# A change to a kernel

A Trainium2 kernel in Tile. Each change is traced through the code before it is run; then its result is given, and at the end why.

## The inputs

From the reference program:

~~~python
D_MODEL = 1024
BATCH = 1
SEQ = 256
DEPTH = 2
N_MIXERS = 2
N_NSA_LAYERS = (DEPTH + 1) // 2
N_DIFF_LAYERS = DEPTH // 2
HEAD_DIM = 64
ROPE_DIM = HEAD_DIM // 4
ROPE_THETA = 500000.0
NSA_HEADS = D_MODEL // HEAD_DIM
NSA_GROUPS = 4
NSA_HPG = NSA_HEADS // NSA_GROUPS
CMP_BLOCK = 32
CMP_STRIDE = 16
CMP_HIDDEN = 2 * HEAD_DIM
SEL_BLOCK = 64
SEL_TOPK = 16
WINDOW = 512
NSA_Q_CHUNK = 64
NSA_Q_W = NSA_HEADS * HEAD_DIM
NSA_KV_W = NSA_GROUPS * HEAD_DIM
NSA_IN = NSA_Q_W + 6 * NSA_KV_W + 3 * NSA_HEADS
DIFF_HEADS = D_MODEL // (2 * HEAD_DIM)
DIFF_V_DIM = 2 * HEAD_DIM
DIFF_W = DIFF_HEADS * 2 * HEAD_DIM
DIFF_IN = 3 * DIFF_W
ATT_BLOCK = 128
D_FF = 4 * D_MODEL
EPS = 1e-6
NEG_INF = -1e30
SEL_FORCE = 1e6
kernel_name = "hybrid_nsa_diffattn_adaln_trunk"
~~~

The reference program's inputs, by name, type and shape:

~~~text
x: float32 [1, 256, 1024]
c: float32 [1, 1024]
positions: int32 [1, 256]
ln_mix_g: float32 [2, 1024]
ln_mlp_g: float32 [2, 1024]
w_ada: float32 [2, 1024, 6144]
b_ada: float32 [2, 6144]
w_mlp_in: float32 [2, 1024, 4096]
w_mlp_out: float32 [2, 4096, 1024]
nsa_w_in: float32 [1, 1024, 2608]
nsa_b_gate: float32 [1, 48]
nsa_q_gain: float32 [1, 64]
nsa_k_gain: float32 [1, 3, 64]
nsa_pe_k: float32 [1, 32, 64]
nsa_w_ck1: float32 [1, 2048, 128]
nsa_w_ck2: float32 [1, 128, 64]
nsa_pe_v: float32 [1, 32, 64]
nsa_w_cv1: float32 [1, 2048, 128]
nsa_w_cv2: float32 [1, 128, 64]
nsa_w_out: float32 [1, 1024, 1024]
diff_w_in: float32 [1, 1024, 3072]
diff_q_gain: float32 [1, 64]
diff_k_gain: float32 [1, 64]
diff_lq1: float32 [1, 64]
diff_lk1: float32 [1, 64]
diff_lq2: float32 [1, 64]
diff_lk2: float32 [1, 64]
diff_subln_g: float32 [1, 128]
diff_w_out: float32 [1, 1024, 1024]
~~~

## The kernel

This version passes the check below.

~~~python
import math
from contextlib import ExitStack
import concourse.bass as bass
import concourse.tile as tile
from concourse import mybir
from concourse._compat import with_exitstack
F32 = mybir.dt.float32
F32R = mybir.dt.float32r
I32 = mybir.dt.int32
AF = mybir.ActivationFunctionType
ALU = mybir.AluOpType
AX = mybir.AxisListType
PSUM = bass.MemoryType.PSUM
P = 128
D = 1024
KT = D // P
S = 256
DFF = 4096
EPS = 1e-6
NEG = -1e30
LAM_INIT = 0.8 - 0.6 * math.exp(-0.3 * 1)
RND = 12582912.0
INV2PI = 0.15915494309189535
PI2 = (6.28125, 0.0019350051879882812, 3.0199157663446334e-07)
HALF_PI = 1.5707963267948966
@with_exitstack
def body(ctx: ExitStack, tc: tile.TileContext, a):
    nc = tc.nc
    vec, act, pool, pe = nc.vector, nc.scalar, nc.gpsimd, nc.tensor
    cp = ctx.enter_context(tc.tile_pool(name="cp", bufs=1))
    wp = ctx.enter_context(tc.tile_pool(name="wp", bufs=1))
    tp = ctx.enter_context(tc.tile_pool(name="tp", bufs=1))
    ap_ = ctx.enter_context(tc.tile_pool(name="ap", bufs=1))
    sp = ctx.enter_context(tc.tile_pool(name="sp", bufs=1))
    pp = ctx.enter_context(tc.tile_pool(name="pp", bufs=1, space=PSUM))
    def bank(tag="tr"):
        return pp.tile([P, 512], F32, name=tag, tag=tag, bufs={"acc": 4, "sc": 2, "tr": 2}[tag])
    def tmp():
        return tp.tile([P, 1024], F32, name="t", tag="t", bufs=4)
    def q4():
        return ap_.tile([P, 4, S], F32, name="q4", tag="q4", bufs=3)
    def z4():
        return ap_.tile([P, 4, S], F32R, name="z4", tag="z4", bufs=4)
    def small(shape, name, bufs=3, dt=F32):
        return sp.tile(shape, dt, name=name, tag=name, bufs=bufs)
    def split(h, l, src):
        act.copy(h, src)
        vec.tensor_tensor(l, src, h.bitcast(F32), op=ALU.subtract)
    def mm3(out, x, w, start, stop):
        pe.matmul(out, x[0], w[0], start=start, stop=False, skip_group_check=True)
        pe.matmul(out, x[0], w[1], start=False, stop=False, skip_group_check=True)
        pe.matmul(out, x[1], w[0], start=False, stop=stop, skip_group_check=True)
    RAW, LOOK = 4, 3
    items, units = [], []
    pos = {"dma": 0, "unit": 0, "use": 0}
    deferred = []
    def k4(r):
        return r.rearrange("p (k n) -> p k n", k=4)
    def plan(srcs, n):
        it = {"src": srcs, "n": n}
        items.append(it)
        ids = []
        for c in range(0, n, 1024):
            ids.append(len(units))
            units.append((len(items) - 1, "w", c, min(n, c + 1024)))
        return ids
    def plan_ada(l, c0, w, fin):
        kk = 2048 // w
        st = {"w": w}
        for k in range(0, KT, kk):
            src = a["w_ada"][l, k * P : (k + kk) * P, c0 : c0 + w].rearrange("(k p) n -> p k n", p=P)
            items.append({"src": [(lambda r, kk=kk: r.rearrange("p (k n) -> p k n", k=kk), src)], "n": 2048})
            for j in range(kk):
                units.append((len(items) - 1, "a", st, k + j, j * w, fin if k + j == KT - 1 else None))
    def plan_ada_pe(srcs, fin):
        for kh in range(2):
            items.append({"src": srcs(kh), "n": 2048})
        units.append((len(items) - 2, "p", fin))
    def plan_first(j):
        def srcs(kh):
            return [((lambda r, e=e: k4(r)[:, :, 256 * e : 256 * e + 256]),
                     a["w_ada"][0, 512 * kh : 512 * kh + 512, c0 : c0 + 256].rearrange("(k p) n -> p k n", p=P))
                    for e, c0 in enumerate((256 * j, D + 256 * j))]
        def fin(acc):
            cs = ada_cols(acc, 4)
            set_shift(0, 0, 2 * j, cs[:, 0:2])
            set_scale(0, 0, 2 * j, cs[:, 2:4])
        plan_ada_pe(srcs, fin)
    done = {}
    def issue(n):
        while pos["dma"] < min(len(items), n):
            it = items[pos["dma"]]
            pos["dma"] += 1
            it["raw"] = wp.tile([P, 2048], F32, name="wr", tag="wr", bufs=RAW)
            for f, src in it["src"]:
                nc.sync.dma_start(f(it["raw"]), src)
    def do_unit():
        u = pos["unit"]
        pos["unit"] += 1
        i = units[u][0]
        issue(i + RAW)
        r = items[i]["raw"]
        if units[u][1] == "w":
            _, _, c, e = units[u]
            h = wp.tile([P, 1024], F32R, name="wh", tag="wh", bufs=LOOK + 1)[:, 0 : e - c]
            l = wp.tile([P, 1024], F32R, name="wl", tag="wl", bufs=LOOK + 1)[:, 0 : e - c]
            split(h, l, r[:, c:e])
            done[u] = (h, l)
        elif units[u][1] == "p":
            fin = units[u][2]
            ps = bank()
            for k in (4, 5, 6, 7, 0, 1, 2, 3):
                c = k % 4
                pe.matmul(ps[32 * c : 32 * c + 32, :], condz[:, k], k4(items[i + k // 4]["raw"])[:, c], start=k >= 4,
                          stop=k < 4, skip_group_check=True, tile_position=(0, 32 * c))
            acc = tp.tile([P, 1024], F32, name="acc", tag="acc", bufs=2)[:, 0:512]
            act.copy(acc, ps)
            fin(acc)
        else:
            _, _, st, k, c, fin = units[u]
            w = st["w"]
            if k == 0:
                st["acc"] = tp.tile([P, 1024], F32, name="acc", tag="acc", bufs=2)[:, 0:w]
                vec.tensor_scalar(st["acc"], r[:, c : c + w], cond[:, 0:1], None, op0=ALU.mult)
            else:
                vec.scalar_tensor_tensor(st["acc"], r[:, c : c + w], cond[:, k : k + 1], st["acc"], op0=ALU.mult,
                                         op1=ALU.add)
            if fin is not None:
                fin(st["acc"])
    def run_deferred(force=False):
        while deferred and (force or deferred[0][0] <= pos["use"]):
            deferred.pop(0)[1]()
    def use(u):
        pos["use"] += 1
        ahead = 0
        for v in range(u, len(units)):
            if units[v][1] == "w":
                ahead += 1
                if ahead > LOOK - 1:
                    break
            while pos["unit"] <= v:
                do_unit()
        run_deferred()
        h, l = done.pop(u)
        return lambda c, w: (h[:, c : c + w], l[:, c : c + w])
    def weave(side, fill):
        for n in side:
            for _ in range(n or 0):
                next(fill, None)
        for _ in fill:
            pass
    def chain(*gens):
        for g in gens:
            yield from g
    ident = cp.tile([P, P], F32, name="ident")
    consts = cp.tile([P, 384 + 8 + 34], F32, name="consts")
    stage = [small([P, 512], "qn", 2) for _ in range(2)]
    c_rows = stage[0][0:8, 0:P]
    posi = stage[0][0:2, P : 2 * P].bitcast(I32)
    posf = stage[0][0:2, 2 * P : 3 * P]
    brows = stage[1][:, 0:P]
    NR = 44
    rows = stage[1][0:NR, P : 2 * P]
    nc.scalar.dma_start(c_rows, a["c"].rearrange("o (k p) -> (o k) p", p=P))
    nc.sync.dma_start(ident, a["consts"][:, 0:128])
    xt = cp.tile([P, 2, D], F32, name="xt")
    xv = a["x"].rearrange("o (t p) d -> p (o t) d", p=P)
    for t in range(2):
        nc.sync.dma_start(xt[:, t], xv[:, t])
    for r0, n, src in ((0, 96, a["b_ada"].rearrange("l (j p) -> (l j) p", p=P)),
                       (96, 16, a["ln_mix_g"].rearrange("l (k p) -> (l k) p", p=P)),
                       (112, 16, a["ln_mlp_g"].rearrange("l (k p) -> (l k) p", p=P))):
        nc.sync.dma_start(brows[r0 : r0 + n, :], src)
    nc.scalar.dma_start(posi, a["positions"].rearrange("o (t p) -> (o t) p", p=P))
    nc.scalar.dma_start(consts, a["consts"][:, 128:])
    cmask = consts[:, 0:256]
    bdones = consts[:, 256:384]
    invf = consts[:, 384:392]
    mcmp = consts[:, 392:424].rearrange("p (t c) -> p t c", t=2)
    rowm = consts[:, 424:426]
    onesP = cp.tile([P, P], F32, name="onesP")
    vec.memset(onesP, 1.0)
    kz = ap_.tile([P, 8, 2, S], F32, name="kz", tag="kz")
    vt = ap_.tile([P, 2, D], F32, name="vt", tag="vt")
    def rsqrt_mean(ss, w, shape, name):
        m, r, t = (small(shape, name + c) for c in "mrt")
        vec.tensor_scalar(m, ss, 1.0 / w, EPS, op0=ALU.mult, op1=ALU.add)
        act.activation(t, m, AF.Ln)
        act.activation(r, t, AF.Exp, scale=-0.5)
        vec.tensor_tensor(t, r, r, op=ALU.mult)
        vec.tensor_tensor(t, t, m, op=ALU.mult)
        vec.tensor_scalar(t, t, -0.5, 1.5, op0=ALU.mult, op1=ALU.add)
        vec.tensor_tensor(r, r, t, op=ALU.mult)
        return r
    vec.tensor_copy(posf, posi)
    cps = bank()
    pe.transpose(cps[:, 0:2], posf, ident[0:2, 0:2])
    pe.transpose(cps[:, 2:10], c_rows, ident[0:8, 0:8])
    pcol = small([P, 2], "pcol", 1)
    vec.tensor_copy(pcol, cps[:, 0:2])
    ccol = small([P, 8], "ccol", 1)
    vec.tensor_copy(ccol, cps[:, 2:10])
    ang = small([P, 2, 8], "ang", 1)
    for t in range(2):
        vec.tensor_scalar(ang[:, t], invf, pcol[:, t : t + 1], None, op0=ALU.mult)
    kk = small([P, 2, 8], "kk", 1)
    vec.tensor_scalar(kk, ang, INV2PI, RND, op0=ALU.mult, op1=ALU.add)
    vec.tensor_scalar(kk, kk, RND, None, op0=ALU.subtract)
    for c in PI2:
        vec.scalar_tensor_tensor(ang, kk, -c, ang, op0=ALU.mult, op1=ALU.add)
    aab = small([P, 2, 8], "aab", 1)
    vec.tensor_scalar(aab, ang, -1.0, None, op0=ALU.mult)
    vec.tensor_tensor(aab, aab, ang, op=ALU.max)
    vec.tensor_scalar(aab, aab, -1.0, HALF_PI, op0=ALU.mult, op1=ALU.add)
    trig = small([P, 2, 2, 8], "trig", 1)
    act.activation(trig[:, 0], aab, AF.Sin)
    sin_i = act.activation(trig[:, 1], ang, AF.Sin)
    ctx.enter_context(tc.issue_after(sin_i.ins))
    ld_i = act.preload_act_table_set("natural_log_exp_and_others")
    ctx.enter_context(tc.issue_after(ld_i.ins))
    cex = small([P, 8], "cex", 1)
    act.activation(cex, ccol, AF.Exp, scale=-1.0)
    vec.tensor_scalar(cex, cex, 1.0, None, op0=ALU.add)
    vec.reciprocal(cex, cex)
    cond = cp.tile([P, 8], F32, name="cond")
    vec.tensor_tensor(cond, ccol, cex, op=ALU.mult)
    condz = cp.tile([P, 8, 32], F32, name="condz")
    vec.memset(condz, 0.0)
    vec.tensor_copy(condz[:, :, 0], cond)
    modA, modB = {}, {}
    for l in range(2):
        for m in range(2):
            modA[l, m] = cp.tile([P, 8], F32, name=f"mA{l}{m}")
            modB[l, m] = cp.tile([P, 8], F32, name=f"mB{l}{m}")
    gates_row = {}
    def ada_cols(acc, n):
        bk = bank().rearrange("p (b c) -> p b c", c=64)
        for b in range(n):
            pe.matmul(bk[:, b], acc[:, b * P : (b + 1) * P], onesP[:, 0:64], start=True, stop=True)
        return bk[:, 0:n, 0]
    def set_shift(l, m, k0, cs):
        n = cs.shape[1]
        b0 = 48 * l + 24 * m + k0
        vec.tensor_tensor(modB[l, m][:, k0 : k0 + n], cs, bcol[:, b0 : b0 + n], op=ALU.add)
    def set_scale(l, m, k0, cs):
        n = cs.shape[1]
        b0 = 48 * l + 24 * m + 8 + k0
        c0 = 96 + 16 * m + 8 * l + k0
        A = modA[l, m][:, k0 : k0 + n]
        vec.tensor_tensor(A, cs, bcol[:, b0 : b0 + n], op=ALU.add)
        vec.scalar_tensor_tensor(A, A, 1.0, bcol[:, c0 : c0 + n], op0=ALU.add, op1=ALU.mult)
    def fin_shift(l, m):
        return lambda acc: set_shift(l, m, 0, ada_cols(acc, 8))
    def fin_scale(l, m):
        return lambda acc: set_scale(l, m, 0, ada_cols(acc, 8))
    def gate_bias(l, m):
        g = cp.tile([P, D], F32, name="g", tag="g", bufs=1)
        c0 = (2 + 3 * m) * D
        nc.gpsimd.dma_start(g, a["b_ada"][l : l + 1, c0 : c0 + D].to_broadcast([P, D]))
        return g
    def gate_half(g, n, acc):
        bk = bank()
        pe.matmul(bk, onesP, acc, start=True, stop=True)
        ns = slice(n * 512, (n + 1) * 512)
        vec.tensor_tensor(g[:, ns], bk, g[:, ns], op=ALU.add)
    def fin_gate(l, m):
        def f(acc):
            g = gate_bias(l, m)
            for n in range(2):
                gate_half(g, n, acc[:, n * 512 : (n + 1) * 512])
            gates_row[l, m] = g
        return f
    def plan_part_pe(l, m, j):
        g = {}
        def srcs(n):
            c0 = (3 * m + j) * D + 512 * n
            return lambda kh: [(k4, a["w_ada"][l, 512 * kh : 512 * kh + 512, c0 : c0 + 512]
                                .rearrange("(k p) n -> p k n", p=P))]
        def fin(n):
            def f(acc):
                if j < 2:
                    (set_shift, set_scale)[j](l, m, 4 * n, ada_cols(acc, 4))
                    return
                if n == 0:
                    g[0] = gate_bias(l, m)
                gate_half(g[0], n, acc)
                gates_row[l, m] = g[0]
            return f
        for n in range(2):
            plan_ada_pe(srcs(n), fin(n))
    def plan_part(l, m, j):
        fin = (fin_shift(l, m), fin_scale(l, m), fin_gate(l, m))[j]
        plan_ada(l, (3 * m + j) * D, 1024, fin)
    w_in = a["nsa_w_in"].rearrange("o (k p) n -> p (o k) n", p=P)
    w_dif = a["diff_w_in"].rearrange("o (k p) n -> p (o k) n", p=P)
    w_no = a["nsa_w_out"].rearrange("o (f h i d) n -> (o f) h d i n", f=2, h=2, i=4)
    w_do = a["diff_w_out"].rearrange("o (f i p) n -> p (o f) i n", f=2, i=4)
    def plan_rows(src3, c0):
        return [u for kh in range(2) for u in plan([(k4, src3[:, 4 * kh : 4 * kh + 4, c0 : c0 + 512])], 2048)]
    def plan_nsa_out(f, n):
        return plan([((lambda r, h=h: k4(r[64 * h : 64 * h + 64])), w_no[f, h, :, :, n * 512 : (n + 1) * 512])
                     for h in range(2)], 2048)
    def plan_diff_out(f, n):
        return plan([(k4, w_do[:, f, :, n * 512 : (n + 1) * 512])], 2048)
    U = {}
    for j in range(4):
        plan_first(j)
        for k in (2 * j, 2 * j + 1):
            U["kv", k] = plan([(lambda r: r[:, 0:1584], w_in[:, k, 1024:2608])], 1584)
    U["q", 0] = plan_rows(w_in, 0)
    U["q", 1] = plan_rows(w_in, 512)
    plan_part_pe(0, 0, 2)
    U["o", 0] = plan_nsa_out(0, 0) + plan_nsa_out(0, 1)
    plan_part_pe(0, 1, 0)
    plan_part_pe(0, 1, 1)
    U["o", 1] = plan_nsa_out(1, 0) + plan_nsa_out(1, 1)
    def plan_mlp(l, extra):
        w1 = a["w_mlp_in"][l].rearrange("(k p) n -> p k n", p=P)
        w2 = a["w_mlp_out"][l].rearrange("(f p) n -> p f n", p=P)
        NB = DFF // 512
        def up(b):
            for f2 in range(2):
                c0 = b * 512 + f2 * 256
                U["up", l, b, f2] = plan([(lambda r: r.rearrange("p (k n) -> p k n", k=8), w1[:, :, c0 : c0 + 256])],
                                         2048)
        def down(b):
            for n in range(2):
                U["dn", l, b, n] = plan([(k4, w2[:, 4 * b : 4 * b + 4, n * 512 : (n + 1) * 512])], 2048)
        up(0)
        for b in range(1, NB):
            up(b)
            if extra:
                plan_part(*extra.pop(0))
            down(b - 1)
        down(NB - 1)
    plan_mlp(0, [(0, 1, 2), (1, 0, 0), (1, 0, 1), (1, 1, 0)])
    for j, nm in enumerate(("k", "q", "v", "k", "q", "v")):
        U["d" + nm, j // 3] = plan_rows(w_dif, {"q": 0, "k": 1024, "v": 2048}[nm] + 512 * (j // 3))
    U["do", 0] = plan_diff_out(0, 0) + plan_diff_out(0, 1)
    plan_part(1, 0, 2)
    plan_part(1, 1, 1)
    U["do", 1] = plan_diff_out(1, 0) + plan_diff_out(1, 1)
    plan_mlp(1, [(1, 1, 2)])
    def norm_rows(t):
        xh = tmp()
        ss = small([P, 1], "lnss")
        act.activation(xh, xt[:, t], AF.Square, accum_out=ss)
        r = rsqrt_mean(ss, D, [P, 1], "ln")
        act.mul(xh, xt[:, t], r)
        return xh
    bcol = cp.tile([P, P], F32, name="bcol")
    cps = bank()
    pe.transpose(cps[:, 0:P], brows, ident)
    vec.tensor_copy(bcol, cps[:, 0:P])
    hh = ap_.tile([P, KT, S], F32R, name="hh", tag="hh")
    hl = ap_.tile([P, KT, S], F32R, name="hl", tag="hl")
    hf4 = [tmp().rearrange("p (k s) -> p k s", k=4) for _ in range(2)]
    for t in range(2):
        xh = norm_rows(t)
        for q in range(2):
            bk = bank()
            for j in range(4):
                k = 4 * q + j
                pe.transpose(bk[:, j * P : (j + 1) * P], xh[:, k * P : (k + 1) * P], ident)
            act.copy(hf4[q][:, :, t * P : (t + 1) * P], bk.rearrange("p (j s) -> p j s", j=4))
    issue(RAW)
    vec.memset(rows, 0.0)
    for r0, n, src in (
        (0, 16, a["nsa_pe_k"].rearrange("o (m r) d -> (o m) (r d)", r=2)),
        (16, 16, a["nsa_pe_v"].rearrange("o (m r) d -> (o m) (r d)", r=2)),
        (32, 1, a["diff_subln_g"]),
    ):
        nc.gpsimd.dma_start(rows[r0 : r0 + n, :], src)
    for r0, n, src in ((33, 1, a["nsa_q_gain"]), (34, 3, a["nsa_k_gain"].rearrange("o j d -> (o j) d")),
                       (37, 1, a["diff_q_gain"]), (38, 1, a["diff_k_gain"])):
        nc.gpsimd.dma_start(rows[r0 : r0 + n, :].rearrange("p (h d) -> p h d", h=2),
                            src[:, None, :].to_broadcast([n, 2, 64]))
    nc.gpsimd.dma_start(rows[39:40, 0:48], a["nsa_b_gate"])
    for j, n in enumerate(("diff_lq1", "diff_lq2", "diff_lk1", "diff_lk2")):
        nc.gpsimd.dma_start(rows[40 + j : 41 + j, 0:64], a[n])
    b_kc, b_vc, b_ks = bank("acc"), bank("acc"), bank("acc")
    b_m = [bank("acc"), bank("sc")]
    b_v = [bank("sc"), bank("tr")]
    for k in range(KT):
        if k % 2 == 0:
            while pos["unit"] < U["kv", k][0]:
                do_unit()
            run_deferred(True)
        hk = hf4[k // 4][:, k % 4]
        act.activation(hk, hk, AF.Identity, scale=modA[0, 0][:, k : k + 1], bias=modB[0, 0][:, k : k + 1])
        split(hh[:, k], hl[:, k], hk)
        while pos["unit"] <= U["kv", k][1]:
            do_unit()
        wu = [done.pop(u) for u in U["kv", k]]
        def w_(c, n):
            return tuple(z[:, c % 1024 : c % 1024 + n] for z in wu[c // 1024])
        st, sp_ = k == 0, k == KT - 1
        x_ = hh[:, k], hl[:, k]
        for bk, c0 in ((b_kc, 0), (b_vc, 256)):
            for m in range(2):
                mm3(bk[:, m * S : (m + 1) * S], w_(c0 + m * P, P), x_, st and m == 0, sp_)
        for t in range(2):
            ts = slice(t * P, (t + 1) * P)
            x_ = hh[:, k, ts], hl[:, k, ts]
            mm3(b_ks[:, t * 256 : t * 256 + 256], x_, w_(512, 256), st and t == 0, sp_)
            mm3(b_m[t][:, 0:256], x_, w_(768, 256), st, sp_)
            mm3(b_m[t][:, 256:512], x_, w_(1024, 256), False, sp_)
            mm3(b_v[t][:, 0:304], x_, w_(1280, 304), st, sp_)
    cols = cp.tile([P, NR], F32, name="cols")
    cps = bank()
    pe.transpose(cps[:, 0:NR], rows, ident[0:NR, 0:NR])
    vec.tensor_copy(cols, cps[:, 0:NR])
    gps = bank()
    for j, r in enumerate((33, 35, 36, 37, 38, 39)):
        n = 48 if r == 39 else 16
        pe.matmul(gps[:, 16 * j : 16 * j + n], ident[0:NR, r : r + 1].to_broadcast([NR, P]), rows[:, 0:n],
                  start=True, stop=True)
    gbg = cp.tile([P, 128], F32, name="gbg")
    vec.tensor_copy(gbg, gps[:, 0:128])
    gr = gbg[:, 0:80].rearrange("p (j d) -> p j d", j=5)
    bg = gbg[:, 80:128]
    pe2 = (cols[:, 0:16], cols[:, 16:32])
    gq_full, gk0 = cols[:, 33:34], cols[:, 34:35]
    subg = small([P, 1], "subg", 1)
    vec.tensor_scalar(subg, cols[:, 32:33], 1.0 - LAM_INIT, None, op0=ALU.mult)
    grot = cp.tile([P, 5], F32, name="grot")
    for j, cidx in enumerate((33, 35, 36, 37, 38)):
        vec.tensor_copy(grot[:, j : j + 1], cols[:, cidx : cidx + 1])
    vec.memset(grot[0:16, :], 1.0)
    vec.memset(grot[64:80, :], 1.0)
    csg = cp.tile([P, 5, 2, 2, 2, 8], F32, name="csg")
    for j in range(5):
        for cs in range(2):
            for t in range(2):
                vec.tensor_tensor(csg[:, j, cs, t], trig[:, cs, t][:, None, :].to_broadcast([P, 2, 8]),
                                  gr[:, j].rearrange("p (r f) -> p r f", r=2), op=ALU.mult)
    lp = small([64, 2], "lp", 1)
    vec.tensor_tensor(lp, cols[0:64, 40:42], cols[0:64, 42:44], op=ALU.mult)
    lps = bank()
    pe.matmul(lps[:, 0:2], onesP[0:64, :], lp, start=True, stop=True)
    le = small([P, 2], "le", 1)
    act.activation(le, lps[:, 0:2], AF.Exp)
    nlam = cp.tile([P, 1], F32, name="nlam")
    vec.tensor_tensor(nlam, le[:, 0:1], le[:, 1:2], op=ALU.subtract)
    vec.tensor_scalar(nlam, nlam, LAM_INIT, -1.0, op0=ALU.add, op1=ALU.mult)
    def rope(q, j, t, nh):
        q2 = q[:, :, 0:16].rearrange("p h (r f) -> p h r f", r=2)
        A = small([P, 8, 2, 8], "ropeA", 1)[:, 0:nh]
        B = small([P, 8, 2, 8], "ropeB", 1)[:, 0:nh]
        for o, cs in ((A, 0), (B, 1)):
            vec.tensor_tensor(o, q2, csg[:, j, cs, t][:, None, :, :].to_broadcast([P, nh, 2, 8]), op=ALU.mult)
        vec.tensor_tensor(q[:, :, 0:8], A[:, :, 0], B[:, :, 1], op=ALU.subtract)
        vec.tensor_tensor(q[:, :, 8:16], A[:, :, 1], B[:, :, 0], op=ALU.add)
    def head_norms(blocks, j, nh, finish, perm=False, plain=None, fill=1):
        n = nh * 64
        rs, qs = [], []
        for b in blocks:
            sq = tmp()[:, 0:n]
            act.activation(sq, b, AF.Square)
            ss = small([P, 8], "hns")[:, 0:nh]
            vec.reduce_sum(ss, sq.rearrange("p (h d) -> p h d", d=64), axis=AX.X)
            rs.append(rsqrt_mean(ss, 64, [P, nh], f"hn{nh}"))
        yield fill
        for b, r in zip(blocks, rs):
            q = small([P, 512], "qn", 2)[:, 0:n]
            qh, src = (z.rearrange("p (h d) -> p h d", d=64) for z in (q, b))
            if perm:
                for h in range(2):
                    vec.tensor_tensor(qh.rearrange("p (i h) d -> p h i d", h=2)[:, h], src[:, 4 * h : 4 * h + 4],
                                      r[:, 4 * h : 4 * h + 4, None].to_broadcast([P, 4, 64]), op=ALU.mult)
            else:
                vec.tensor_tensor(qh, src, r[:, :, None].to_broadcast([P, nh, 64]), op=ALU.mult)
            qs.append(q)
        yield fill
        if plain is not None:
            for t, q in enumerate(qs):
                bk = bank()
                for i in range(n // P):
                    pe.transpose(bk[:, i * P : (i + 1) * P], q[:, i * P : (i + 1) * P], ident)
                plain(t, bk)
        for t, q in enumerate(qs):
            rope(q.rearrange("p (h d) -> p h d", d=64), j, t, nh)
        yield fill
        for t, q in enumerate(qs):
            bk = bank()
            for i in range(n // P):
                pe.transpose(bk[:, i * P : (i + 1) * P], q[:, i * P : (i + 1) * P], ident)
            finish(t, bk)
    def to_kz(j, h0, nh):
        def f(t, bk):
            for ab in range(2):
                ps_ = slice(64 * ab, 64 * ab + 64)
                vec.tensor_scalar(kz[ps_, h0 : h0 + nh, ab, t * P : (t + 1) * P],
                                  bk[ps_, 0 : nh * P].rearrange("p (g s) -> p g s", g=nh), grot[ps_, j : j + 1], None,
                                  op0=ALU.mult)
        return f
    def to_q4(dst, gain):
        def f(t, bk):
            act.activation(dst[:, :, t * P : (t + 1) * P], bk.rearrange("p (i s) -> p i s", i=4), AF.Copy, scale=gain)
        return f
    def proj_rows(us):
        bks = [bank("acc") for _ in range(2)]
        def steps():
            for e, u in enumerate(us):
                w = use(u)
                for k2 in range(2):
                    k = 2 * e + k2
                    for t in range(2):
                        ts = slice(t * P, (t + 1) * P)
                        mm3(bks[t], (hh[:, k, ts], hl[:, k, ts]), w(k2 * 512, 512), k == 0, k == KT - 1)
                yield
        return bks, steps()
    vcp = vt[:, :, 512:1024].rearrange("p t (g i d) -> p t g i d", g=2, i=4)
    gates = cp.tile([P, 2, 16, 3], F32, name="gates")
    gcmp = cp.tile([P, 2, 16], F32, name="gcmp")
    kcbd = cp.tile([P, 2, 2, 16], F32, name="kcbd")
    pool.memset(kz, 0.0)
    pool.memset(kcbd, 0.0)
    kc2 = []
    for bk in (b_kc, b_vc):
        c2 = tmp()[:, 0:512].rearrange("p (g j) -> p g j", g=4)
        for gp in range(2):
            for h in range(2):
                for par in range(2):
                    src = bk[64 * h : 64 * h + 64, gp * S : gp * S + S].rearrange("p (j r) -> p r j", r=2)[:, par]
                    (act.copy if par else vec.tensor_copy)(c2[64 * par : 64 * par + 64, 2 * gp + h], src)
        kc2.append(c2)
    for br in range(2):
        for t in range(2):
            vps = b_m[t][:, 0:256] if br == 0 else b_v[t][:, 0:256]
            act.copy(vt[:, t, 256 * br : 256 * br + 256], vps)
    def kv_post():
        yield from head_norms([b_ks[:, 0:256], b_ks[:, 256:512]], 1, 4, to_kz(1, 0, 2))
        yield from head_norms([b_m[0][:, 256:512], b_m[1][:, 256:512]], 2, 4, to_kz(2, 2, 2))
        for t in range(2):
            gz = small([P, 48], "gz", 2)
            vec.tensor_tensor(gz, b_v[t][:, 256:304], bg, op=ALU.add)
            act.activation(gz, gz, AF.Exp, scale=-1.0)
            vec.tensor_scalar(gz, gz, 1.0, None, op0=ALU.add)
            vec.reciprocal(gates[:, t].rearrange("p h j -> p (h j)"), gz)
            vec.tensor_scalar(gcmp[:, t], gates[:, t, :, 0], rowm[:, t : t + 1], None, op0=ALU.mult)
        yield 0
    def compress():
        hid, w2 = [], []
        hbs = []
        for kv, w1n, w2n in ((0, "nsa_w_ck1", "nsa_w_ck2"), (1, "nsa_w_cv1", "nsa_w_cv2")):
            z = tmp()[:, 0:960].rearrange("p (m g c) -> p m g c", m=16, g=4)
            for mh in range(2):
                for g in range(4):
                    vec.tensor_tensor(z[:, 8 * mh : 8 * mh + 8, g],
                                      kc2[kv][:, g, 8 * mh : 8 * mh + 120].rearrange("p (c m) -> p m c", m=8),
                                      pe2[kv][:, 8 * mh : 8 * mh + 8][:, :, None].to_broadcast([P, 8, 15]), op=ALU.add)
            hb = bank()
            for m in range(16):
                pe.matmul(hb[:, 0:60], w1c[2 * kv + m // 8][:, m % 8], z[:, m].rearrange("p g c -> p (g c)"), start=m == 0, stop=m == 15)
            hbs.append(hb)
            yield 0
        for kv in range(2):
            hb = hbs[kv]
            he = small([P, 60], "he", 2)
            act.activation(he, hb[:, 0:60], AF.Exp, scale=-1.0)
            vec.tensor_scalar(he, he, 1.0, None, op0=ALU.add)
            vec.reciprocal(he, he)
            hd = small([P, 4, 15], "hid", 2)
            vec.tensor_tensor(hd.rearrange("p g c -> p (g c)"), hb[:, 0:60], he, op=ALU.mult)
            hid.append(hd)
        yield 1
        kb = bank()
        for h in range(2):
            pe.matmul(kb[64 * h : 64 * h + 64, 0:30], w2c[0], hid[0].rearrange("p (gp h) c -> p h gp c", h=2)[:, h],
                      start=True, stop=True)
        sq = small([P, 30], "csq", 1)
        act.activation(sq, kb[:, 0:30], AF.Square)
        hp = [tmp() for _ in range(2)]
        for gp in range(2):
            pool.memset(hp[gp], 0.0)
            for g2 in range(2):
                for i in range(4):
                    o0 = (4 * g2 + i) * P + 32 * i + 16 * g2
                    vec.tensor_copy(hp[gp][:, o0 : o0 + 15], hid[1][:, 2 * gp + g2])
        yield 1
        sb = bank()
        pe.matmul(sb[:, 0:30], bdones, sq, start=True, stop=True)
        rr = rsqrt_mean(sb[:, 0:30], 64, [P, 30], "cr")
        for h in range(2):
            ps_ = slice(64 * h, 64 * h + 64)
            vec.scalar_tensor_tensor(kcbd[ps_, :, h, 0:15], kb[ps_, 0:30].rearrange("p (g c) -> p g c", g=2),
                                     gk0[ps_], rr[ps_].rearrange("p (g c) -> p g c", g=2), op0=ALU.mult, op1=ALU.mult)
        yield 0
        for gp in range(2):
            vb = bank()
            for e in range(8):
                pe.matmul(vb[:, 64 * e : 64 * e + 64], hp[gp][:, e * P : (e + 1) * P], w2c[1], start=True, stop=True)
            act.copy(vt[:, gp, 512:1024], vb)
        yield 0
    w1c, w2c = [], []
    for w1n, w2n in (("nsa_w_ck1", "nsa_w_ck2"), ("nsa_w_cv1", "nsa_w_cv2")):
        w1v = a[w1n].rearrange("o (e m p) n -> p (o e) m n", p=P, e=2)
        for e in range(2):
            w1 = ap_.tile([P, 8, P], F32, name="w1c", tag="z4", bufs=4)
            nc.sync.dma_start(w1, w1v[:, e])
            w1c.append(w1)
        w2 = small([P, 64], "w2c", 2)
        nc.sync.dma_start(w2, a[w2n].rearrange("o p n -> (o p) n"))
        w2c.append(w2)
    def cmp_branch(hf, qC):
        bk = bank()
        for t in range(2):
            for i in range(4):
                c0 = t * P + 32 * i
                pe.matmul(bk[:, c0 : c0 + 32], qC[:, i, t * P : (t + 1) * P],
                          kcbd[:, hf].rearrange("p h c -> p (h c)"), start=True, stop=True)
        sc = tmp()[:, 0:256].rearrange("p (t e c) -> p t e c", t=2, e=8)
        bv = bk[:, 0:256].rearrange("p (t e c) -> p t e c", t=2, e=8)
        mx = small([P, 2, 8], "cmx", 2)
        for t in range(2):
            vec.tensor_tensor(sc[:, t], bv[:, t], mcmp[:, t][:, None, :].to_broadcast([P, 8, 16]), op=ALU.add)
        vec.reduce_max(mx, sc, axis=AX.X)
        vec.tensor_tensor(sc, sc, mx[:, :, :, None].to_broadcast([P, 2, 8, 16]), op=ALU.subtract)
        act.activation(sc, sc, AF.Exp, scale=0.125)
        sm = small([P, 2, 8], "csm", 2)
        vec.reduce_sum(sm, sc, axis=AX.X)
        vec.reciprocal(sm, sm)
        gv = gcmp[:, :, 8 * hf : 8 * hf + 8].rearrange("p t (h i) -> p t i h", h=2)
        smv = sm.rearrange("p t (i h) -> p t i h", h=2)
        for t in range(2):
            vec.tensor_tensor(smv[:, t], smv[:, t], gv[:, t], op=ALU.mult)
        vec.tensor_tensor(sc, sc, sm[:, :, :, None].to_broadcast([P, 2, 8, 16]), op=ALU.mult)
        yield 1 - hf
        bk = bank()
        for t in range(2):
            pe.transpose(bk[:, t * P : (t + 1) * P], sc[:, t].rearrange("p e c -> p (e c)"), ident)
        pc = small([P, S], "pcT", 2)
        act.copy(pc, bk[:, 0:256])
        pcs[hf] = pc
    pcs = {}
    T2 = ((0, slice(0, 128)), (1, slice(128, 384)))
    class Pair:
        def __init__(s, hf, i, qT):
            s.hf, s.i, s.qT = hf, i, qT
            s.mx, s.nb, s.sm = (small([P, 2, 2, 2], n) for n in ("mx", "nb", "sm"))
            s.pr = ap_.tile([P, 2, 2, 384], F32, name="pr", tag="pr", bufs=2)
            s.pts = {}
        def scores(s, br):
            kb = kz[:, 2 * br + s.hf]
            p0, p1 = bank("sc"), bank("sc")
            pe.matmul(p0[:, 0:256], s.qT[:, s.i, 0:P], kb[:, :, 0:P], start=True, stop=True)
            pe.matmul(p1, s.qT[:, s.i, P:S], kb, start=True, stop=True)
            for t, (ps, w, m) in enumerate(((p0, P, cmask[:, 128:256]), (p1, 256, cmask))):
                for h in range(2):
                    vec.tensor_tensor_reduce(s.pr[:, br, h, T2[t][1]], ps[:, h * w : (h + 1) * w], m, 1.0, -3e38,
                                             ALU.add, ALU.max, s.mx[:, br, h, t : t + 1])
            vec.tensor_scalar(s.nb[:, br], s.mx[:, br], -0.125, None, op0=ALU.mult)
        def exps(s, br):
            for h in range(2):
                for t, sl in T2:
                    act.activation(s.pr[:, br, h, sl], s.pr[:, br, h, sl], AF.Exp, scale=0.125,
                                   bias=s.nb[:, br, h, t : t + 1], accum_out=s.sm[:, br, h, t : t + 1])
        def norms(s, br):
            vec.reciprocal(s.sm[:, br], s.sm[:, br])
            a0 = 8 * s.hf + s.i
            vec.tensor_tensor(s.sm[:, br], s.sm[:, br],
                              gates[:, :, a0 : a0 + 5 : 4, 1 + br].rearrange("p t h -> p h t"), op=ALU.mult)
        def scale(s, br, h):
            for t, sl in T2:
                vec.tensor_scalar(s.pr[:, br, h, sl], s.pr[:, br, h, sl], s.sm[:, br, h, t : t + 1], None, op0=ALU.mult)
        def trans(s, br, h):
            tb = bank()
            for e in range(3):
                pe.transpose(tb[:, e * P : (e + 1) * P], s.pr[:, br, h, e * P : (e + 1) * P], ident)
            pt = small([P, 384], "pT", 4)
            act.copy(pt, tb[:, 0:384])
            s.pts[br, h] = pt
        def values(s, oh, ol):
            ob = bank()
            g0 = 2 * s.hf
            for br in range(2):
                for h in range(2):
                    vs = slice(256 * br + 64 * (g0 + h), 256 * br + 64 * (g0 + h) + 64)
                    pe.matmul(ob[64 * h : 64 * h + 64, 0:256], vt[:, 0, vs], s.pts[br, h][:, 0:256], start=br == 0,
                              stop=False, skip_group_check=True)
                for h in range(2):
                    vs = slice(256 * br + 64 * (g0 + h), 256 * br + 64 * (g0 + h) + 64)
                    pe.matmul(ob[64 * h : 64 * h + 64, P:S], vt[:, 1, vs], s.pts[br, h][:, 256:384], start=False,
                              stop=False, skip_group_check=True)
            for h in range(2):
                pe.matmul(ob[64 * h : 64 * h + 64, 0:256], vcp[:, s.hf, h, s.i], pcs[s.hf], start=False, stop=True,
                          skip_group_check=True)
            split(oh[:, s.i], ol[:, s.i], ob[:, 0:256])
    def pairs(hf, qT, prev=None):
        for i in range(4):
            cur = Pair(hf, i, qT)
            cur.scores(0)
            yield 0
            if prev is not None:
                for h in range(2):
                    prev.scale(0, h)
                    prev.trans(0, h)
            cur.scores(1)
            cur.exps(0)
            yield 1 if hf == 0 or i > 0 else 0
            if prev is not None:
                for h in range(2):
                    prev.scale(1, h)
                    prev.trans(1, h)
                yield 0
                prev.values(*o4[prev.hf])
            cur.exps(1)
            cur.norms(0)
            cur.norms(1)
            prev = cur
        left.append(prev)
    def drain(prev):
        yield 1
        for br in range(2):
            for h in range(2):
                prev.scale(br, h)
                prev.trans(br, h)
        yield 1
        prev.values(*o4[prev.hf])
    left = []
    def out_proj(o, us0, us1, g, l, m):
        bks = [[bank("acc") for _ in range(2)] for _ in range(2)]
        def one(f, n, e, w, t):
            for i in (2 * e, 2 * e + 1):
                ts = slice(t * P, (t + 1) * P)
                mm3(bks[t][n], (o[f][0][:, i, ts], o[f][1][:, i, ts]), w((i - 2 * e) * 512, 512), f == 0 and i == 0,
                    f == 1 and i == 3)
        def first():
            for n in range(2):
                for e in range(2):
                    w = use(us0[2 * n + e])
                    for t in range(2):
                        one(0, n, e, w, t)
                    yield
        def second():
            for n in range(2):
                ws = [use(us1[2 * n + e]) for e in range(2)]
                for t in range(2):
                    for e in range(2):
                        one(1, n, e, ws[e], t)
                    yield t, n
        return bks, first(), second()
    def residual(t, n, bk, g):
        ns = slice(n * 512, (n + 1) * 512)
        y = tmp()[:, 0:512]
        vec.tensor_tensor(y, bk, g[:, ns], op=ALU.mult)
        vec.tensor_tensor(xt[:, t, ns], xt[:, t, ns], y, op=ALU.add)
    def prenorm(l, m, t):
        xh = norm_rows(t)
        ts = slice(t * P, (t + 1) * P)
        for q in range(2):
            bk = bank()
            for j in range(4):
                k = 4 * q + j
                pe.transpose(bk[:, j * P : (j + 1) * P], xh[:, k * P : (k + 1) * P], ident)
            h4 = tmp()[:, 0:512].rearrange("p (j s) -> p j s", j=4)
            for j in range(4):
                k = 4 * q + j
                vec.tensor_scalar(h4[:, j], bk[:, j * P : (j + 1) * P], modA[l, m][:, k : k + 1],
                                  modB[l, m][:, k : k + 1], op0=ALU.mult, op1=ALU.add)
            qs = slice(4 * q, 4 * q + 4)
            split(hh[:, qs, ts], hl[:, qs, ts], h4)
    def mlp(l):
        NB = DFF // 512
        hid = {}
        acc = [[None] * 2 for _ in range(2)]
        def up(b):
            zh, zl = z4(), z4()
            for f2 in range(2):
                bk = bank("sc")
                for e, u in enumerate(U["up", l, b, f2]):
                    w = use(u)
                    for k4_ in range(4):
                        k = 4 * e + k4_
                        for f in range(2):
                            mm3(bk[:, f * S : (f + 1) * S], w(k4_ * 256 + f * P, P), (hh[:, k], hl[:, k]),
                                k == 0 and f == 0, k == KT - 1)
                r = tmp()[:, 0:512]
                act.activation(r, bk, AF.Relu)
                s2 = tmp()[:, 0:512]
                act.activation(s2, r, AF.Square)
                fs = slice(2 * f2, 2 * f2 + 2)
                split(zh[:, fs].rearrange("p f s -> p (f s)"), zl[:, fs].rearrange("p f s -> p (f s)"), s2)
            hid[b] = (zh, zl)
        def down(b):
            zh, zl = hid.pop(b)
            for n in range(2):
                for e, u in enumerate(U["dn", l, b, n]):
                    w = use(u)
                    for t in range(2):
                        ts = slice(t * P, (t + 1) * P)
                        if acc[n][t] is None:
                            acc[n][t] = bank("acc")
                        for f in (2 * e, 2 * e + 1):
                            mm3(acc[n][t], (zh[:, f, ts], zl[:, f, ts]), w((f - 2 * e) * 512, 512),
                                b == 0 and f == 0, b == NB - 1 and f == 3)
        up(0)
        for b in range(1, NB):
            up(b)
            down(b - 1)
        down(NB - 1)
        return acc
    bq0, g0 = proj_rows(U["q", 0])
    weave(chain(kv_post(), compress()), g0)
    o4 = [(z4(), z4()) for _ in range(2)]
    bq1, g1 = proj_rows(U["q", 1])
    qT0, qC0 = q4(), q4()
    weave(chain(head_norms(bq0, 0, 8, to_q4(qT0, grot[:, 0:1]), True, to_q4(qC0, gq_full)), cmp_branch(0, qC0),
                pairs(0, qT0)), g1)
    qT1, qC1 = q4(), q4()
    bks, first, second = out_proj(o4, U["o", 0], U["o", 1], None, 0, 1)
    weave(chain(head_norms(bq1, 0, 8, to_q4(qT1, grot[:, 0:1]), True, to_q4(qC1, gq_full), 0), cmp_branch(1, qC1),
                pairs(1, qT1, left.pop()), (x for _ in range(1) for x in drain(left.pop()))), first)
    for t, n in second:
        run_deferred(True)
        residual(t, n, bks[t][n], gates_row[0, 0])
        if n == 1:
            prenorm(0, 1, t)
    acc = mlp(0)
    run_deferred(True)
    for t in range(2):
        for n in range(2):
            residual(t, n, acc[n][t], gates_row[0, 1])
        prenorm(1, 0, t)
    pool.memset(kz, 0.0)
    o4 = [(z4(), z4()) for _ in range(2)]
    class Head:
        def __init__(s, h, qT):
            s.h, s.i, s.qT = h, h % 4, qT
            s.mx, s.nb, s.sm = (small([P, 2, 2], n) for n in ("dmx", "dnb", "dsm"))
            s.pr = ap_.tile([P, 2, 2, 384], F32, name="pr", tag="pr", bufs=2)[:, 0]
        def scores(s):
            p0, p1 = bank("sc"), bank("sc")
            pe.matmul(p0[:, 0:256], s.qT[:, s.i, 0:P], kz[:, s.h, :, 0:P], start=True, stop=True)
            pe.matmul(p1, s.qT[:, s.i, P:S], kz[:, s.h], start=True, stop=True)
            for t, (ps, w, m) in enumerate(((p0, P, cmask[:, 128:256]), (p1, 256, cmask))):
                for c in range(2):
                    vec.tensor_tensor_reduce(s.pr[:, c, T2[t][1]], ps[:, c * w : (c + 1) * w], m, 1.0, -3e38,
                                             ALU.add, ALU.max, s.mx[:, t, c : c + 1])
            vec.tensor_scalar(s.nb, s.mx, -0.125, None, op0=ALU.mult)
        def exps(s):
            for c in range(2):
                for t, sl in T2:
                    act.activation(s.pr[:, c, sl], s.pr[:, c, sl], AF.Exp, scale=0.125, bias=s.nb[:, t, c : c + 1],
                                   accum_out=s.sm[:, t, c : c + 1])
        def combine(s):
            vec.reciprocal(s.sm, s.sm)
            vec.tensor_scalar(s.sm[:, :, 1], s.sm[:, :, 1], nlam, None, op0=ALU.mult)
            for t, sl in T2:
                vec.tensor_scalar(s.pr[:, 0, sl], s.pr[:, 0, sl], s.sm[:, t, 0:1], None, op0=ALU.mult)
                vec.scalar_tensor_tensor(s.pr[:, 0, sl], s.pr[:, 1, sl], s.sm[:, t, 1:2], s.pr[:, 0, sl],
                                         op0=ALU.mult, op1=ALU.add)
        def trans(s):
            tb = bank()
            for e in range(3):
                pe.transpose(tb[:, e * P : (e + 1) * P], s.pr[:, 0, e * P : (e + 1) * P], ident)
            s.pt = small([P, 384], "pT", 4)
            act.copy(s.pt, tb[:, 0:384])
        def values(s):
            ob = bank()
            hs = slice(s.h * P, (s.h + 1) * P)
            pe.matmul(ob[:, 0:P], s.pt[:, 0:P], vt[:, 0, hs], start=True, stop=True)
            pe.matmul(ob[:, P:S], s.pt[:, P : 2 * P], vt[:, 0, hs], start=True, stop=False)
            pe.matmul(ob[:, P:S], s.pt[:, 2 * P : 3 * P], vt[:, 1, hs], start=False, stop=True)
            sq = tmp()[:, 0:P]
            ss = small([P, 2], "dss")
            for t in range(2):
                act.activation(sq, ob[:, t * P : (t + 1) * P], AF.Square, accum_out=ss[:, t : t + 1])
            r = rsqrt_mean(ss, 128, [P, 2], "dn")
            s.on = small([P, 512], "qn", 2)[:, 0:256].rearrange("p (t d) -> p t d", t=2)
            for t in range(2):
                vec.tensor_scalar(s.on[:, t], ob[:, t * P : (t + 1) * P], r[:, t : t + 1], None, op0=ALU.mult)
        def finish(s):
            bk = bank()
            for t in range(2):
                pe.transpose(bk[:, t * P : (t + 1) * P], s.on[:, t], ident)
            oh, ol = (z[:, s.i] for z in o4[s.h // 4])
            act.activation(oh, bk[:, 0:256], AF.Copy, scale=subg)
            vec.scalar_tensor_tensor(ol, bk[:, 0:256], subg, oh.bitcast(F32), op0=ALU.mult, op1=ALU.subtract)
    def heads(hs, qT, fill):
        live = []
        for h in list(hs) + [None] * 3:
            live.insert(0, Head(h, qT) if h is not None else None)
            del live[4:]
            c = live + [None] * (4 - len(live))
            if c[0]:
                c[0].scores()
            if c[1]:
                c[1].combine()
                c[1].trans()
            if c[0]:
                c[0].exps()
            yield fill
            if c[3]:
                c[3].finish()
            if c[2]:
                c[2].values()
    def v_evac(j, bks):
        for t in range(2):
            act.copy(vt[:, t, 512 * j : 512 * j + 512], bks[t])
        yield 0
    bk0, gk = proj_rows(U["dk", 0])
    weave(iter(()), gk)
    bq0, gq = proj_rows(U["dq", 0])
    weave(head_norms(bk0, 4, 8, to_kz(4, 0, 4)), gq)
    bv0, gv = proj_rows(U["dv", 0])
    qT0 = q4()
    weave(head_norms(bq0, 3, 8, to_q4(qT0, grot[:, 3:4])), gv)
    bk1, gk = proj_rows(U["dk", 1])
    weave(v_evac(0, bv0), gk)
    bq1, gq = proj_rows(U["dq", 1])
    bq1s = bq1
    weave(chain(head_norms(bk1, 4, 8, to_kz(4, 4, 4)), heads(range(0, 2), qT0, 1)), gq)
    bv1, gv = proj_rows(U["dv", 1])
    qT1 = q4()
    weave(chain(head_norms(bq1, 3, 8, to_q4(qT1, grot[:, 3:4])), heads(range(2, 4), qT0, 1)), gv)
    bks, first, second = out_proj(o4, U["do", 0], U["do", 1], None, 1, 1)
    weave(chain(v_evac(1, bv1), heads(range(4, 8), qT1, 1)), first)
    for t, n in second:
        run_deferred(True)
        residual(t, n, bks[t][n], gates_row[1, 0])
        if n == 1:
            prenorm(1, 1, t)
    acc = mlp(1)
    run_deferred(True)
    ov = a["out"].rearrange("o (t p) d -> p (o t) d", p=P)
    for n in range(2):
        for t in range(2):
            residual(t, n, acc[n][t], gates_row[1, 1])
            ns = slice(n * 512, (n + 1) * 512)
            nc.sync.dma_start(ov[:, t, ns], xt[:, t, ns])
def shape_constants():
    import numpy as np
    c = np.zeros((P, 512 + 8 + 34), np.float32)
    c[:, 0:128] = np.eye(P)
    p = np.arange(P)
    c[:, 256:384] = np.where(p[None, :] <= p[:, None], 0.0, NEG)
    c[:, 384:512] = (p[None, :] // 64) == (p[:, None] // 64)
    c[:, 512:520] = np.float32(500000.0) ** (-np.arange(0, 16, 2, dtype=np.float32) / np.float32(16))
    for t in range(2):
        tok = t * P + p
        for j in range(16):
            ok = (16 * j + 31 <= tok) & (j < 15)
            c[:, 520 + 16 * t + j] = np.where(ok, 0.0, NEG)
        c[:, 552 + t] = tok >= 31
    return c
_INS = ['x', 'c', 'positions', 'ln_mix_g', 'ln_mlp_g', 'w_ada', 'b_ada', 'w_mlp_in', 'w_mlp_out', 'nsa_w_in',
        'nsa_b_gate', 'nsa_q_gain', 'nsa_k_gain', 'nsa_pe_k', 'nsa_w_ck1', 'nsa_w_ck2', 'nsa_pe_v', 'nsa_w_cv1',
        'nsa_w_cv2', 'nsa_w_out', 'diff_w_in', 'diff_q_gain', 'diff_k_gain', 'diff_lq1', 'diff_lk1', 'diff_lq2',
        'diff_lk2', 'diff_subln_g', 'diff_w_out']
def kernel(**inputs):
    import numpy as np
    import concourse.bacc as bacc
    from concourse.bass_utils import run_bass_kernel_spmd
    nc = bacc.Bacc("TRN2", target_bir_lowering=False, num_devices=1)
    arrays, args = {}, {}
    def add(name, arr):
        arrays[f"in_{name}_dram"] = arr
        args[name] = nc.dram_tensor(f"in_{name}_dram", arr.shape, mybir.dt.from_np(arr.dtype),
                                    kind="ExternalInput").ap()
    for name in _INS:
        add(name, np.ascontiguousarray(inputs[name]))
    add("consts", shape_constants())
    args["out"] = nc.dram_tensor("out_0_dram", (1, S, D), F32, kind="ExternalOutput").ap()
    with tile.TileContext(nc) as tc:
        body(tc, args)
    r = run_bass_kernel_spmd(nc, [arrays], core_ids=[0])
    return r.results[0]["out_0_dram"]
~~~

## The check

Each version is built for the chip and then run in the instruction-level simulator with its race detector on. The run must end, and the outputs must be finite and agree with the reference within bounds. A version can fail by a data race, a semaphore race, a deadlock, NaN or inf, wrong values, a read of memory that it has not written, or a refusal by the build. The simulator fills memory that was never written with NaN and refuses most reads of bytes that still belong to an earlier tile. Tile gives a tile its slot at its first write; tiles of one tag take their slots in the order in which the code first writes them, while other ready work may be reordered; a deadlock over slots is found when the kernel is built. The race detector takes semaphore waits and drains, with what follows from them, as order. Queue order serves between TensorE's matmuls and transposes, except in the row-tile case below; on another engine it does not order a compute instruction's write after an earlier compute instruction's read, whatever the distance. It also counts as data races, when nothing orders them, two engines on one PSUM bank and 32-partition quadrant, reads included; two matmuls from different row tiles of one tiling mode into one bank and quadrant; and two Pool instructions in which different Q7 cores both read or both write the same 16 partitions, the cores being counted from each operand's start partition. A wait on an engine's compute instruction covers its earlier compute instructions. Most reads of SBUF or PSUM bytes last written under another tensor's name are refused, padding included.

## Change 1, to the kernel above

~~~diff
--- before.py
+++ after.py
@@ -180,7 +180,7 @@
     rowm = consts[:, 424:426]
     onesP = cp.tile([P, P], F32, name="onesP")
     vec.memset(onesP, 1.0)
-    kz = ap_.tile([P, 8, 2, S], F32, name="kz", tag="kz")
+    kz = ap_.tile([P, 8, S], F32, name="kz", tag="kz")
     vt = ap_.tile([P, 2, D], F32, name="vt", tag="vt")
     def rsqrt_mean(ss, w, shape, name):
         m, r, t = (small(shape, name + c) for c in "mrt")
@@ -488,11 +488,8 @@
             finish(t, bk)
     def to_kz(j, h0, nh):
         def f(t, bk):
-            for ab in range(2):
-                ps_ = slice(64 * ab, 64 * ab + 64)
-                vec.tensor_scalar(kz[ps_, h0 : h0 + nh, ab, t * P : (t + 1) * P],
-                                  bk[ps_, 0 : nh * P].rearrange("p (g s) -> p g s", g=nh), grot[ps_, j : j + 1], None,
-                                  op0=ALU.mult)
+            vec.tensor_scalar(kz[:, h0 : h0 + nh, t * P : (t + 1) * P], bk[:, 0 : nh * P].rearrange("p (g s) -> p g s", g=nh),
+                              grot[:, j : j + 1], None, op0=ALU.mult)
         return f
     def to_q4(dst, gain):
         def f(t, bk):
@@ -514,7 +511,6 @@
     gates = cp.tile([P, 2, 16, 3], F32, name="gates")
     gcmp = cp.tile([P, 2, 16], F32, name="gcmp")
     kcbd = cp.tile([P, 2, 2, 16], F32, name="kcbd")
-    pool.memset(kz, 0.0)
     pool.memset(kcbd, 0.0)
     kc2 = []
     for bk in (b_kc, b_vc):
@@ -635,6 +631,18 @@
         pcs[hf] = pc
     pcs = {}
     T2 = ((0, slice(0, 128)), (1, slice(128, 384)))
+    def score_banks(q, k):
+        bks = bank("sc"), bank("sc")
+        for ts, w, c in ((slice(0, P), P, 0), (slice(P, S), S, P)):
+            for h in range(2):
+                ps_ = slice(64 * h, 64 * h + 64)
+                pe.matmul(bks[h][:, c : c + w], q[ps_, ts], k[ps_, 0:w], start=True, stop=True, skip_group_check=True)
+        return bks
+    def mask_max(bks, pr, mx):
+        for h in range(2):
+            for t, sl in T2:
+                m = cmask if t else cmask[:, P:]
+                vec.tensor_tensor_reduce(pr[:, h, sl], bks[h][:, sl], m, 1.0, -3e38, ALU.add, ALU.max, mx(h, t))
     class Pair:
         def __init__(s, hf, i, qT):
             s.hf, s.i, s.qT = hf, i, qT
@@ -642,14 +650,8 @@
             s.pr = ap_.tile([P, 2, 2, 384], F32, name="pr", tag="pr", bufs=2)
             s.pts = {}
         def scores(s, br):
-            kb = kz[:, 2 * br + s.hf]
-            p0, p1 = bank("sc"), bank("sc")
-            pe.matmul(p0[:, 0:256], s.qT[:, s.i, 0:P], kb[:, :, 0:P], start=True, stop=True)
-            pe.matmul(p1, s.qT[:, s.i, P:S], kb, start=True, stop=True)
-            for t, (ps, w, m) in enumerate(((p0, P, cmask[:, 128:256]), (p1, 256, cmask))):
-                for h in range(2):
-                    vec.tensor_tensor_reduce(s.pr[:, br, h, T2[t][1]], ps[:, h * w : (h + 1) * w], m, 1.0, -3e38,
-                                             ALU.add, ALU.max, s.mx[:, br, h, t : t + 1])
+            mask_max(score_banks(s.qT[:, s.i], kz[:, 2 * br + s.hf]), s.pr[:, br],
+                     lambda h, t: s.mx[:, br, h, t : t + 1])
             vec.tensor_scalar(s.nb[:, br], s.mx[:, br], -0.125, None, op0=ALU.mult)
         def exps(s, br):
             for h in range(2):
@@ -823,7 +825,6 @@
         for n in range(2):
             residual(t, n, acc[n][t], gates_row[0, 1])
         prenorm(1, 0, t)
-    pool.memset(kz, 0.0)
     o4 = [(z4(), z4()) for _ in range(2)]
     class Head:
         def __init__(s, h, qT):
@@ -831,13 +832,7 @@
             s.mx, s.nb, s.sm = (small([P, 2, 2], n) for n in ("dmx", "dnb", "dsm"))
             s.pr = ap_.tile([P, 2, 2, 384], F32, name="pr", tag="pr", bufs=2)[:, 0]
         def scores(s):
-            p0, p1 = bank("sc"), bank("sc")
-            pe.matmul(p0[:, 0:256], s.qT[:, s.i, 0:P], kz[:, s.h, :, 0:P], start=True, stop=True)
-            pe.matmul(p1, s.qT[:, s.i, P:S], kz[:, s.h], start=True, stop=True)
-            for t, (ps, w, m) in enumerate(((p0, P, cmask[:, 128:256]), (p1, 256, cmask))):
-                for c in range(2):
-                    vec.tensor_tensor_reduce(s.pr[:, c, T2[t][1]], ps[:, c * w : (c + 1) * w], m, 1.0, -3e38,
-                                             ALU.add, ALU.max, s.mx[:, t, c : c + 1])
+            mask_max(score_banks(s.qT[:, s.i], kz[:, s.h]), s.pr, lambda c, t: s.mx[:, t, c : c + 1])
             vec.tensor_scalar(s.nb, s.mx, -0.125, None, op0=ALU.mult)
         def exps(s):
             for c in range(2):
~~~

### Trace

1. The hunks in order.
- `kz` shrinks from [P, 8, 2, S] to [P, 8, S] in fp32, pool `ap`, tag `kz`: 16 KiB to 8 KiB per partition.
- `to_kz` writes all 128 partitions in one `tensor_scalar` and no longer two halves into the `ab` axis.
- The first `pool.memset(kz, 0.0)` is removed.
- New `score_banks` (four matmuls of K=64 into two `sc` banks) and `mask_max` (four `tensor_tensor_reduce`).
- `Pair.scores` calls them.
- The second `pool.memset(kz, 0.0)` is removed.
- `Head.scores` calls them.

2. Is every byte of `kz` read also written, without the memsets? In layer 0, `to_kz(1, 0, 2)` writes `kz[:, 0:2, t*128:(t+1)*128]` and `to_kz(2, 2, 2)` writes `kz[:, 2:4, ...]`, for t = 0 and 1, so indices 0 to 3 are full over 256 columns and 128 partitions. `Pair.scores` reads index `2 * br + s.hf`: 0 and 2 for hf=0, 1 and 3 for hf=1. `kv_post` is exhausted in the first `weave`, before `pairs`. Indices 4 to 7 stay unwritten in layer 0 and have no reader there.

3. Layer 1: `to_kz(4, 0, 4)` writes indices 0 to 3 in the weave with `gq` of `U["dq", 0]`. `to_kz(4, 4, 4)` writes 4 to 7 in the chain ahead of `heads(range(0, 2), ...)`. `heads(range(4, 8), ...)` comes two weaves later. Each `kz[:, s.h]` therefore has a writer under the name `kz` before its first read.

4. The source of `to_kz`. With `head_norms(..., 1, 4, ...)`, n = 256, two transposes fill `bk[:, 0:256]`; `to_kz` has nh = 2 and reads `bk[:, 0:256]`. With nh = 8 in `head_norms`, n = 512, four transposes, and `to_kz` nh = 4 reads `bk[:, 0:512]`. Both match. One PSUM tensor input, a pointer scalar `grot[:, j:j+1]` written on all partitions by `vec.tensor_copy(grot[:, j : j + 1], cols[...])`, output in SBUF: legal for VectorE.

5. Waits lost with the memsets. The second memset waited on layer 0's score matmuls and came before layer 1's `to_kz` writes. Now the VectorE write of `kz[:, 0:4]` follows the TensorE reads of the same tile directly. That is a write after read on one tile across engines, and Tile derives a semaphore for it from the tile's access history. The Pool queue loses two instructions; `pool.memset(kcbd, 0.0)` and `pool.memset(hp[gp], 0.0)` touch other tiles.

6. Values. Old form: a K=128 contraction of q against a key zero outside partitions 64·ab to 64·ab+63, which gives the product of half `ab`. New form: `q[ps_, ts]` and `k[ps_, 0:w]` with `ps_` = 64h to 64h+63, the same sum without the zero terms. Trips of `score_banks`:
- t=0, h=0: q partitions 0-63, columns 0:128; k columns 0:128; out `bks[0][:, 0:128]`.
- t=0, h=1: partitions 64-127; out `bks[1][:, 0:128]`.
- t=1, h=0: q columns 128:256; k columns 0:256; out `bks[0][:, 128:384]`.
- t=1, h=1: out `bks[1][:, 128:384]`.
Output is M = 128 queries by 128 or 256 keys, within 512 fp32 columns of one bank.

7. `mask_max` reads `bks[h][:, sl]` with `T2` slices 0:128 and 128:384, exactly the written columns; 384:512 are never read. The mask is `cmask[:, P:]` (128 wide, triangular) for t=0 and `cmask` (256 wide) for t=1, as in the old pairing. `s.pr[:, br]` is [P, 2, 384], so `pr[:, h, sl]` equals the old `s.pr[:, br, h, T2[t][1]]`. For `Head`, `s.pr` is [P, 2, 384] and the lambda receives (h, t) as (c, t), giving `s.mx[:, t, c : c + 1]`. `exps` reads `s.nb[:, t, c : c + 1]` in the same layout.

8. Two `start=True` matmuls share each bank. Does the second spoil the first? The Trainium skill, "PSUM — Partial Sum Buffer", states that such a matmul clears the written-bits of the bank on its quadrants and leaves the data. Columns 0:128 keep their values and nothing accumulates onto them afterwards, since each matmul has `start=True, stop=True`. The page's warning concerns open accumulation groups, and none is open in these banks.

9. Operand legality on TensorE. Both operands start at the same partition, 0 or 64, and the output starts at PSUM partition 0. The Trainium skill, "TensorE: Matmul & The Clock Gate", states that the row position follows the start partition of `lhsT` and `rhs` at 0, 32, 64 or 96, so h=0 is row tile 0 and h=1 is row tile 64. How the builder derives the position without `tile_position` is not in the printed lines. Both operands are plain F32 (`q4()` and `kz`), no float32r mix.

10. Row tiles inside one call. Do two row tiles meet in one bank? `bks[0]` receives only h=0, `bks[1]` only h=1. Both tiles are live together and each is a full bank, so they are two banks. Closed by `bks[h]` being indexed with the same h as `ps_`.

11. Row tiles across calls. Tag `sc` has `bufs` 2. Call n+1 first writes `bks[0]` (row tile 0), then `bks[1]` (row tile 64). The slot of call n's `bks[0]` is freed after its two VectorE reads (h=0), ahead of those for h=1, so the usual order keeps the banks paired with their row tile. If the slots swapped, a new tile still gets its slot only after release of the old one, which depends on the VectorE reads, which waited on the old matmuls. A semaphore chain then separates the two row tiles. The same chain covers the first call, whose slots come from `b_m[1]` and `b_v[0]` after their readers in `kv_post`, and the `sc` banks of `mlp.up`.

12. VectorE reading while TensorE writes one bank. The read of `bks[0][:, 0:128]` overlaps no bytes of the later matmul into `bks[0][:, 128:384]`, yet shares its bank. All four matmuls are traced before any reduce, and Tile serializes any same-bank pair of two engines within a tensor, so the reduce waits for the third matmul.

13. Slots and space. Each call still takes two `sc` tiles, written in order 0 then 1, and their readers need only `pr`, `mx` and `cmask`. The first reduce needs a `pr` slot, freed by an earlier pair's `trans`, which uses `tr` banks and no `sc` bank; no cycle forms. SBUF use falls by 8 KiB.

14. Other K=64 matmul: `pe.matmul(lps[:, 0:2], onesP[0:64, :], lp, ...)` uses row tile 0 into a `tr` bank, never an `sc` bank.

15. Weighing. No unwritten read, wrong index or slot cycle was found. The riskiest new access is the row-tile-64 matmul running beside the row-tile-0 one, and `pe.matmul(bks[h][:, c : c + w], q[ps_, ts], k[ps_, 0:w], ...)` gives each its own bank. The remaining doubt is the builder's handling of the partition-64 operands. The version is expected to pass.

Verdict before the run: it passes the check (chance of passing: 88 in 100).

### Result

The version passed the check.

## Why change 1 passed

A near version failed with a data race:

~~~text
PsumBankConflict: PSUM bank conflict (core 0): PE WRITE(sc_1334) and the earlier PE WRITE(sc_1334) both use PSUM bank 6, partitions 0-31, and nothing orders them: the earlier instruction is PE instruction #561 and engine PE is only synchronized with PE instructions through #536. PSUM collision: two Tensor Engine matmuls from different row tiles (stationary operands at SBUF partitions 0 and 64, tiling mode 64x128) write the same PSUM bank quadrant (partitions 0-127 and 0-127) without ordering. The PE array runs different row tiles of one tiling mode concurrently; on trn2 this is NRT error 1004 (PSUM_COLLISION) at 4 or more fp32 columns per matmul and silently wrong sums at 1-2 columns.
[cut]
~~~

From that version to this one (the hunks that bear on the fault; 2 others are left out):

~~~diff
--- before.py
+++ after.py
@@ -634,9 +634,14 @@
     def score_banks(q, k):
         bks = bank("sc"), bank("sc")
-        for bk, ts, w in zip(bks, (slice(0, P), slice(P, S)), (P, S)):
+        for ts, w, c in ((slice(0, P), P, 0), (slice(P, S), S, P)):
             for h in range(2):
                 ps_ = slice(64 * h, 64 * h + 64)
-                pe.matmul(bk[:, h * w : (h + 1) * w], q[ps_, ts], k[ps_, 0:w], start=True, stop=True)
+                pe.matmul(bks[h][:, c : c + w], q[ps_, ts], k[ps_, 0:w], start=True, stop=True, skip_group_check=True)
         return bks
+    def mask_max(bks, pr, mx):
+        for h in range(2):
+            for t, sl in T2:
+                m = cmask if t else cmask[:, P:]
+                vec.tensor_tensor_reduce(pr[:, h, sl], bks[h][:, sl], m, 1.0, -3e38, ALU.add, ALU.max, mx(h, t))
     class Pair:
         def __init__(s, hf, i, qT):
~~~

The change drops the zero-padded `kz` and contracts each head over 64 partitions, so the score matmuls now start at SBUF partition 0 or 64: two row tiles. The rule stands in the message and in the Trainium skill, "PSUM — Partial Sum Buffer", which agree: two row tiles of one tiling mode may not write one bank and quadrant without ordering, and queue order does not supply it.

The near version wrote `bk[:, h * w : (h + 1) * w]`, one bank per query block, so h=0 and h=1 landed back to back in the same tile. That fits the message: both writes are to `sc_1334`, bank 6, with stationary operands at partitions 0 and 64. Disjoint columns did not help. The pair is likely the two h trips on one `bk`.

This version writes `bks[h][:, c : c + w]` from `q[ps_, ts]`, with `ps_` built from the same h, so each bank sees one row tile: columns 0:128, then 128:384. `mask_max` reads `bks[h][:, sl]` over those same ranges. A reused `sc` slot is ordered through the VectorE reads that precede its release. The kernel before the change was safe because its score matmuls contracted over all 128 partitions. The chip was not run.

The trace in hindsight. Step 10 decided it: `bks[h]` takes the same h as `ps_`, which is the line the near version lacked. Step 9 rested on an unprinted line, how the builder places partition-64 operands without `tile_position`; the build accepted them, and the near message names stationary operands at partitions 0 and 64, so that doubt is settled for the simulator. Step 11 guessed the usual slot order but did not depend on it; the detector found no conflict across calls. Steps 5 and 12 relied on Tile's derived waits, and the pass bears them out.

To carry over. When a change cuts a 128-partition contraction into matmuls whose operands start at partitions 0 and 64, check which PSUM bank and quadrant each one writes: row tiles of one tiling mode that would share both need their own live PSUM tiles, or a wait or an explicit drain between them, since disjoint columns of one bank and quadrant still collide.
